# Hyena-mLSTM mixer, MLP, attention-pooling and expert-retrieval layers on 256 tokens

A Trainium2 kernel in Tile, and a series of changes to it. Each change is traced through the code, then its result is given.

The kernel carries 256 tokens of width 1024 through a Hyena and mLSTM mixer, a squared-ReLU MLP, an attention and pooling layer, and an expert retrieval layer. The weights in `A["ws"]` are loaded by DMA into `raw` tiles, split by ScalarE and by VectorE or GpSimd into `whi`/`wlo` pairs, and multiplied on TensorE as three matmuls per product. Beside this work `ada` loads 48 units of `A["ada"]`, eight for each of six vectors; each call first scales and adds the units loaded before, then loads new ones. `ada_sum` then sums a vector over the partitions with a matmul against `ones`. Buffers come from pools with a fixed number of slots per name, and a tile takes a slot that an earlier tile's last reader has released.

## The inputs

The reference program's inputs, by name, type and shape:

~~~text
x: float32 [1, 256, 1024]
norm_mix_pre: float32 [1024]
norm_mix_post: float32 [1024]
norm_mlp_pre: float32 [1024]
norm_mlp_post: float32 [1024]
w_in: float32 [1024, 3600]
b_gates: float32 [16]
conv_w: float32 [3, 2560]
conv_b: float32 [2560]
mlstm_norm_w: float32 [512]
hyena_norm_w: float32 [512]
filt_w1: float32 [33, 64]
filt_b1: float32 [64]
filt_w2: float32 [64, 64]
filt_b2: float32 [64]
filt_w3: float32 [64, 64]
filt_b3: float32 [64]
filt_w4: float32 [64, 2048]
filt_freq: float32 [3, 64]
filt_bias: float32 [2, 512]
w_out: float32 [1024, 1024]
w_mlp_in: float32 [1024, 4096]
w_mlp_out: float32 [4096, 1024]
c_2: float32 [1, 1024]
w_ada_2: float32 [1, 1024, 6144]
b_ada_2: float32 [1, 6144]
norm1_g_2: float32 [1, 1024]
w_in_2: float32 [1, 1024, 2048]
pool_w_2: float32 [1, 4, 128, 128]
pool_scale_2: float32 [1, 512]
w_out_2: float32 [1, 1024, 1024]
norm2_g_2: float32 [1, 1024]
peer_wq_2: float32 [1, 1024, 2048]
peer_subkeys_2: float32 [1, 2, 128, 128]
peer_u_2: float32 [1, 16384, 1024]
peer_v_2: float32 [1, 16384, 1024]
final_g_2: float32 [1024]
~~~

## The kernel

This version passes the check below. Parts that the changes do not touch are left out, as marked.

~~~python
import math
from contextlib import ExitStack
import numpy as np
import concourse.bass as bass
import concourse.tile as tile
from concourse import mybir
F32 = mybir.dt.float32
F32R = mybir.dt.float32r
I32 = mybir.dt.int32
U32 = mybir.dt.uint32
BF = mybir.dt.bfloat16
F16 = mybir.dt.float16
AF = mybir.ActivationFunctionType
OP = mybir.AluOpType
AX = mybir.AxisListType
S = 256
D = 1024
EPS = 1e-6
MAGIC = 12582912.0
RSQRT = (0.6758666038513184, 520012000.0, 1.6168338060379028, 2.0819191932678223, 1.9504718780517578)
NEG = -1e30
GATE = 32768.0
NBLK = 128
LEAD = 33
LAST = 3
SCRATCH = 44
_COLS = {}
# ... lines 28 to 36 left out
CHUNKS = (("conv", 10), ("mv", 2), ("mo", 2), ("wout", 4), ("w1", 16), ("w2", 16),
          ("qkvu", 8), ("wout2", 4), ("wq", 8))
def kernel_body(tc, A, out):
    nc = tc.nc
    V, SC, G, PE = nc.vector, nc.scalar, nc.gpsimd, nc.tensor
    PS = bass.MemoryType.PSUM
# ... lines 43 to 47 left out
    with ExitStack() as top:
        res = top.enter_context(tc.tile_pool(name="res", bufs=1))
        actp = top.enter_context(tc.tile_pool(name="actp", bufs=1))
        tiny = top.enter_context(tc.tile_pool(name="tiny", bufs=2))
        xstack = ExitStack()
        xp = xstack.enter_context(tc.tile_pool(name="xp", bufs=1))
        pacc = top.enter_context(tc.tile_pool(name="pacc", bufs=1, space=PS))
        rings = [3, 0, 0, 0]
        def cycle(i, names):
            rings[i] += 1
            return pacc.tile([128, 512], F32, name=names[rings[i] % len(names)])
        def bank():
            return cycle(1, [f"bank{i}" for i in range(rings[0])])
        def hbank():
            return cycle(2, ("acc0", "acc1"))
        def mbank():
            return cycle(3, ("acc2", "acc3", "bank3"))
        turn = [0]
        def aux():
            turn[0] += 1
            return pacc.tile([128, 512], F32, name=f"acc{turn[0] % 4}")
        x = [xp.tile([128, D], F32, name=f"x{t}") for t in range(2)]
        for t in range(2):
            nc.sync.dma_start(x[t], A["x"][t])
        cols = res.tile([128, colmap["all"][1]], F32, name="cols")
        nc.sync.dma_start(cols, A["cols"])
        cst = res.tile([128, 128], F32, name="cst")
        nc.sync.dma_start(cst, A["ident"])
        def col(name, i):
            a, _ = colmap[name]
            return cols[:, a + i:a + i + 1]
        ident = cst
        ones = res.tile([128, 128], F32, name="ones")
        V.memset(ones, 1.0)
        def rsqrt(dst, ss, n, scale):
            v = tiny.tile([128, 8], F32, name="rs_v")[:, :n]
            t = tiny.tile([128, 8], F32, name="rs_t")[:, :n]
            k, m, c1, c2, c3 = RSQRT
            V.tensor_scalar(v, ss, -k * scale if isinstance(scale, float) else scale, -k * EPS, op0=OP.mult, op1=OP.add)
            V.tensor_scalar(dst.bitcast(I32), v.bitcast(I32), -0.5, m, op0=OP.mult, op1=OP.add)
            def square():
                if n == 1:
                    V.scalar_tensor_tensor(t, dst, v, dst, op0=OP.mult, op1=OP.mult)
                else:
                    V.tensor_mul(t, dst, dst)
                    V.tensor_mul(t, t, v)
# ... lines 94 to 98 left out
        def sum_squares(src, scr):
            ss = tiny.tile([128, 3], F32, name="ss")
            if isinstance(src, (list, tuple)):
                for i in range(2):
                    SC.activation(scr[:, 512 * i:512 * i + 512], src[i], AF.Square, accum_out=ss[:, i:i + 1])
                V.tensor_add(ss[:, 2:3], ss[:, 0:1], ss[:, 1:2])
            else:
                SC.activation(scr, src, AF.Square, accum_out=ss[:, 2:3])
            return ss[:, 2:3]
        def row_rstd(src, scr):
            r = tiny.tile([128, 1], F32, name="rstd")
            rsqrt(r, sum_squares(src, scr), 1, 1.0 / D)
            return r
        def act_tile():
            act_tile.t = actp.tile([128, 8, 2, 256], F32R, name="act")
            return act_tile.t[:, :, 0, :], act_tile.t[:, :, 1, :]
# ... lines 115 to 124 left out
        def transposed_tile(src, t, hi, lo, scale, ks=range(8), reverse=False):
            ts = slice(t * 128, t * 128 + 128)
            for k0 in ks[::4]:
                p = bank()
                qs = {k: p[:, k % 4 * 128:k % 4 * 128 + 128] for k in range(k0, k0 + 4)}
                for k, q in qs.items():
                    PE.transpose(q, src[:, k * 128:k * 128 + 128], ident)
                for k, q in qs.items():
                    if reverse:
                        q = q[:, ::-1]
                    SC.activation(hi[:, k, ts], q, AF.Copy, scale=scale(k))
                    V.scalar_tensor_tensor(lo[:, k, ts], q, scale(k), hi[:, k, ts].bitcast(F32), op0=OP.mult,
                                           op1=OP.subtract)
        def bcast(name, t):
            a = A[name]
            nc.sync.dma_start(t, bass.AP(tensor=a.tensor, offset=a.offset, ap=[[0, 128], [1, a.shape[-1]]]))
            return t
        streams = ExitStack()
        raw = streams.enter_context(tc.tile_pool(name="raw", bufs=3, side="right"))
        whl = streams.enter_context(tc.tile_pool(name="whl", bufs=3, side="right"))
        more = ExitStack()
        whl2 = more.enter_context(tc.tile_pool(name="whl2", bufs=2, side="right"))
        ring = [0, [whl] * 3 + [whl2] * 2]
        rawring = [0, [raw] * 3]
        def load(name, i):
            pool = rawring[1][rawring[0] % len(rawring[1])]
            rawring[0] += 1
            r = pool.tile([128, 2048], F32, name="raw")
            nc.sync.dma_start(r, A["ws"][base[name] + i])
            return r
        def split(r, half, eng=V):
            pool = ring[1][ring[0] % len(ring[1])]
            ring[0] += 1
            h = pool.tile([128, 1024], F32R, name="whi")
            l = pool.tile([128, 1024], F32R, name="wlo")
            src = r[:, half * 1024:half * 1024 + 1024]
            SC.copy(h, src)
            eng.tensor_sub(l, src, h.bitcast(F32))
            return h, l
        def chunk(r, eng=(V, V)):
            hs = [split(r, 0, eng[0]), split(r, 1, eng[1])]
            def at(c, n):
                h, l = hs[c // 1024]
                c %= 1024
                return h[:, c:c + n], l[:, c:c + n]
            return at
        def mm3(o, lh, ll, rh, rl, start, stop):
            PE.matmul(o, ll, rh, start=start, stop=False)
            PE.matmul(o, lh, rl, start=False, stop=False)
            PE.matmul(o, lh, rh, start=False, stop=stop)
        def chan_pair(w, act):
            p, (hi, lo) = bank(), act
            for u in range(2):
                for k in range(8):
                    mm3(p[:, u * 256:u * 256 + 256], *w(k * 256 + u * 128, 128), hi[:, k, :], lo[:, k, :],
                        k == 0, k == 7)
            return p[:, :256], p[:, 256:]
        silc = xp.tile([128, 8], F32, name="silc")
        units = [0, 0]
        mods = {}
        g2keep = tc.dram_tile([128, D], F32, name="g2keep")
        def rada():
            units[1] += 1
            return ada.pools[units[1] % len(ada.pools)].tile([128, D], F32, name="rada")
        def ada(n):
            for v, k, r in ada.loaded:
                if k == 0:
                    mods[v] = (pm if v else xp).tile([128, D], F32, name=f"mod{v}")
                    G.memset(mods[v], 0.0)
                    nc.sync.dma_start(mods[v][0:1, :], A["b_ada"][:, v * D:v * D + D])
                tc.keep_in_program_order(SC.activation(r, r, AF.Copy, scale=silc[:, k:k + 1]))
                G.tensor_add(mods[v], mods[v], r)
            ada.loaded = []
            for _ in range(min(n, 48 - units[0])):
                r = rada()
                nc.sync.dma_start(r, A["ada"][units[0]])
                ada.loaded.append((*divmod(units[0], 8), r))
                units[0] += 1
        ada.loaded = []
        def ada_sum(v):
            m = mods[v]
            for n in range(2):
                p = bank()
                PE.matmul(p, ones, m[:, n * 512:n * 512 + 512], start=True, stop=True)
                SC.copy(m[:, n * 512:n * 512 + 512], p)
            if v in (1, 4):
                V.scalar_tensor_tensor(m, m, 1.0, bcast("norm1" if v == 1 else "norm2", rada()), op0=OP.add,
                                       op1=OP.mult)
        with ExitStack() as b1:
            p1 = b1.enter_context(tc.tile_pool(name="p1", bufs=1))
            s1 = b1.enter_context(tc.tile_pool(name="s1", bufs=2))
            yp = b1.enter_context(tc.tile_pool(name="yp", bufs=1))
            pas = ExitStack()
            pa = pas.enter_context(tc.tile_pool(name="pa", bufs=1))
            filt = ExitStack()
            p0 = filt.enter_context(tc.tile_pool(name="p0", bufs=1, side="right"))
            wgate = raw.tile([128, 2048], F32, name="raw")
            nc.sync.dma_start(wgate[:, :1024], A["wg"])
            hn = act_tile()
            scr = [p0.tile([128, D], F32, name=n) for n in ("ev", "od")]
# ... lines 225 to 228 left out
            g = p1.tile([128, 256], F32, name="g")
# ... lines 230 to 235 left out
            gf, ab, bc, cm, av = (p1.tile([64, 256], F32, name=n) for n in ("gf", "ab", "bc", "cm", "av"))
# ... lines 237 to 249 left out
            nm = p1.tile([64, 256], F32, name="ab")
            V.scalar_tensor_tensor(nm, bc, -1.0, cm, op0=OP.mult, op1=OP.subtract)
            V.tensor_scalar(cm, cm, -1.0, None, op0=OP.mult)
            aT = p1.tile([128, 2, 36], F32, name="aT")
            enm = p1.tile([128, 2, 36], F32, name="enm")
# ... lines 255 to 263 left out
            cv = {}
            tok = {}
            order = [("conv", j) for j in (4, 5, 0, 1, 2, 3)] + [("mv", 0), ("mv", 1)]
            order += [("conv", j) for j in range(6, 10)] + [("mo", 0), ("mo", 1)]
            ready = []
            def take(*which):
                for _ in range(2 - len(ready)):
                    if order:
                        ready.append((order[0], chunk(load(*order.pop(0)), (V, G))))
                at, w = ready.pop(0)
                assert at == which
                return w
            def conv_chunk(j):
                later = []
                w = take("conv", j)
                for u, p in enumerate(chan_pair(w, hn)):
                    i = 2 * j + u
                    first = pa.tile([128, 256], F32, name=f"cv{i}") if i < 8 else s1.tile([128, 256], F32, name="cvh")
                    SC.activation(first, p, AF.Identity, scale=col("cw1", i), bias=col("cb", i))
                    V.scalar_tensor_tensor(first[:, 1:], p[:, :255], col("cw0", i), first[:, 1:], op0=OP.mult,
                                           op1=OP.add)
                    if i < 8:
                        cv[i] = first
                        V.scalar_tensor_tensor(first[:, :255], p[:, 1:], col("cw2", i), first[:, :255], op0=OP.mult,
                                               op1=OP.add)
                        SC.activation(first, first, AF.Silu)
                        continue
                    r = s1.tile([128, 256], F32, name="cvr", bufs=4)
                    V.scalar_tensor_tensor(r[:, :128], p[:, 1:129], col("cw2", i), first[:, :128], op0=OP.mult,
                                           op1=OP.add)
                    V.scalar_tensor_tensor(r[:, 255:128:-1], p[:, 129:], col("cw2", i), first[:, 128:255],
                                           op0=OP.mult, op1=OP.add)
                    V.tensor_copy(r[:, 128:129], first[:, 255:])
                    grp, c = divmod(i - 8, 4)
                    if c == 0:
                        tok[grp] = p1.tile([128, 2, 512], F32, name=f"tok{grp % 2}")
                    later.append((grp, c, r))
                def tokens():
                    q = bank()
                    for u, (grp, c, r) in enumerate(later):
                        for t in range(2):
                            PE.transpose(q[:, (2 * u + t) * 128:(2 * u + t) * 128 + 128], r[:, t * 128:t * 128 + 128],
                                         ident)
                    grp, c, _ = later[0]
                    SC.copy(tok[grp][:, :, c * 128:c * 128 + 256].rearrange("p t (u c) -> p u t c", u=2),
                            q.rearrange("p (u t c) -> p u t c", u=2, t=2))
                return tokens
            def tok_major(name, evac):
                ps = [bank(), bank()]
                for c in range(2):
                    w = take(name, c)
                    for kk in range(4):
                        k = 4 * c + kk
                        for t in range(2):
                            s = slice(t * 128, t * 128 + 128)
                            mm3(ps[t], hn[0][:, k, s], hn[1][:, k, s], *w(kk * 512, 512), k == 0, k == 7)
                    if c == 1:
                        for t in range(2):
                            evac(t, ps[t])
                    yield
            hyf = p0.tile([64, 256 + 64 * 3 + 2048], F32, name="hyf")
            nc.sync.dma_start(hyf, A["hyf"])
            tok4 = conv_chunk(4)
            masks = p0.tile([128, 256], F32, name="kk")
            nc.sync.dma_start(masks, A["masks"])
            identb = p1.tile([128, 128], BF, name="identb")
            G.tensor_copy(identb, ident)
            maskb = p1.tile([128, 256], BF, name="maskb")
# ... lines 332 to 334 left out
            def sine(i):
                p = hbank()[:64, :256]
                PE.matmul(p, hyf[:, 256 + 64 * i:320 + 64 * i], prev[0], start=True, stop=True)
                arg = p0.tile([64, 256], F32, name="arg")
                V.tensor_scalar(arg, p, col("fb", i)[:64], col("freq", i)[:64], op0=OP.add, op1=OP.mult)
                kk = p0.tile([128, 256], F32, name="kk")[:64]
# ... lines 341 to 345 left out
                nh = p0.tile([64, 256], F32, name="nh")
# ... lines 347 to 349 left out
            fdft = p0.tile([128, 512], F32, name="fdft")
            nc.sync.dma_start(fdft, A["fdft"])
            window = p0.tile([128, 1024], F32, name="window")
            nc.sync.dma_start(window, A["window"])
            dft = p1.tile([128, 1024], F32, name="dft")
            nc.sync.dma_start(dft, A["dft"])
            def filters(o):
                ev, od = (p0.tile([128, 2, 512], F32, name=n) for n in ("ev", "od"))
                for t in range(2):
# ... lines 359 to 362 left out
                    kf, kb = (p0.tile([128, 512], F32, name=n) for n in ("kf", "kb"))
# ... lines 364 to 370 left out
                for i, src in enumerate((ev, od)):
# ... lines 372 to 375 left out
                    e = p0.tile([128, 512], F32, name="ek")
                    SC.copy(e, pe)
                    s0, s1_ = spec[o, 0, i], spec[o, 1, i] = [p1.tile([128, 512], F32, name=f"sp{o}{k}{i}")
                                                             for k in range(2)]
                    V.tensor_add(s0, e, po)
                    if i == 0:
                        V.tensor_sub(s1_, e, po)
                    else:
                        V.tensor_sub(s1_, po, e)
            sine(0)
# ... lines 386 to 397 left out
            filt.close()
            hy = ExitStack()
            pb_ = hy.enter_context(tc.tile_pool(name="pb", bufs=2, side="right"))
            ada.pools = [hy.enter_context(tc.tile_pool(name="ra", bufs=2, side="right"))]
            ada(1)
            def fold(z):
                sd = pb_.tile([128, 2, 512], F32, name="sd")
                V.tensor_add(sd[:, 0], z[:, 0], z[:, 1])
                V.tensor_sub(sd[:, 1], z[:, 0], z[:, 1])
                return sd
            def hyena(o, z):
                sd = fold(z)
                ab_ = pb_.tile([128, 2, 2, 512], F32, name="ab", bufs=1)
                for k in range(2):
                    up, um = hbank(), hbank()
                    PE.matmul(up, dft[:, k * 128:k * 128 + 128], sd[:, k], start=True, stop=True)
                    PE.matmul(um, dft[:, 256 + k * 128:384 + k * 128], sd[:, 1 - k], start=True, stop=True)
                    kc, ks = spec[o, k, 0], spec[o, k, 1]
                    for i, (ka, kb) in enumerate(((kc, ks), (ks, kc))):
                        t0, t1 = (pb_.tile([128, 512], F32, name=n) for n in ("t0", "t1"))
                        V.tensor_mul(t0, um, kb)
                        V.tensor_mul(t1, up, ka)
                        if i == 0:
                            V.tensor_add(ab_[:, k, 0], t1, t0)
                        else:
                            V.tensor_sub(ab_[:, k, 1], t0, t1)
                pA, pB = hbank(), hbank()
                for i, p in enumerate((pA, pB)):
                    for k in range(2):
                        m = 512 + (256 * (i ^ k)) + k * 128
                        PE.matmul(p, dft[:, m:m + 128], ab_[:, k, i ^ k], start=k == 0, stop=k == 1)
                yA = pb_.tile([128, 512], F32, name="yA", bufs=1)
                SC.copy(yA, pA)
                zz = pb_.tile([128, 2, 512], F32, name="sd")
                V.tensor_add(zz[:, 0], yA, pB)
                V.tensor_sub(zz[:, 1], yA, pB)
                return zz
            mv = [pa.tile([128, 4, 129], F32, name=f"mv{t}") for t in range(2)]
            mo = [pa.tile([128, 512], F32, name=f"mo{t}") for t in range(2)]
            for t in range(2):
                G.memset(mv[t][:, :, 128:], 1.0)
            for _ in tok_major("mv", lambda t, p: SC.copy(mv[t][:, :, :128], p.rearrange("p (h c) -> p h c", h=4))):
                pass
            blk = {(0, 0, 0): 0, (0, 0, 1): 128, (0, 1, 1): 256, (1, 0, 0): 0, (1, 1, 0): 128, (1, 1, 1): 256}
            yy = x
            def mlstm_weights(h):
                sp = mbank()
                for st in range(2):
                    PE.matmul(sp[:, st * 256:st * 256 + 256], cv[4 + h][:, st * 128:st * 128 + 128], cv[h],
                              start=True, stop=True)
                ws = []
                for d in range(2):
                    r = h + 32 * d
                    e = mbank()
                    sel = ident[:64, r:r + 1].to_broadcast([64, 128])
                    cols_of = ((0, 128, 0), (128, 384, 0)) if d else ((0, 256, 0), (256, 384, 128))
                    w = pa.tile([128, 384], F32, name="w", bufs=4)
                    for st, (a, b, t0) in enumerate(cols_of):
                        dg = 256 * st
                        PE.matmul(e[:, a:b], sel, cm[:, t0:t0 + b - a], start=True, stop=False)
                        PE.matmul(e[:, dg:dg + 128], identb, maskb[:, 128 * d:128 * d + 128], start=False, stop=True)
                        tc.keep_in_program_order(SC.activation(w[:, a:b], e[:, a:b], AF.Exp, bias=aT[:, st, r:r + 1]))
                        V.scalar_tensor_tensor(w[:, a:b], w[:, a:b], 128 ** -0.5,
                                               sp[:, st * 256 + t0:st * 256 + t0 + b - a], op0=OP.mult, op1=OP.mult)
                    ws.append(w)
                return ws
            def mlstm_heads(h, ws):
                hs = slice(h * 128, h * 128 + 128)
                for d in range(2):
                    r, w = h + 32 * d, ws[d]
                    nb = mbank()
                    for t in range(2):
                        st = [s for s in range(2) if (d, s, t) in blk]
                        for s in st:
                            c = blk[d, s, t]
                            PE.matmul(nb[:, t * 129:t * 129 + 129], w[:, c:c + 128], mv[s][:, h, :],
                                      start=s == st[0], stop=s == st[-1])
                    nv = nb[:, :258].rearrange("p (t c) -> p t c", t=2)
                    den = s1.tile([128, 2], F32, name="den")
                    SC.activation(den, nv[:, :, 128], AF.Abs)
                    V.tensor_max(den, den, enm[:, :, r])
                    V.reciprocal(den, den)
                    for t in range(2):
                        if d == 0:
                            SC.activation(yy[t][:, hs], nv[:, t, :128], AF.Copy, scale=den[:, t:t + 1])
                        else:
                            V.scalar_tensor_tensor(yy[t][:, hs], nv[:, t, :128], den[:, t:t + 1], yy[t][:, hs],
                                                   op0=OP.mult, op1=OP.add)
            tc.keep_in_program_order(SC.activation(enm, enm, AF.Exp))
            z = hyena(0, tok[0])
            w0 = mlstm_weights(0)
            tok6 = conv_chunk(6)
            ada(2)
            mlstm_heads(0, w0)
            w1 = mlstm_weights(1)
            tok7 = conv_chunk(7)
            ada(2)
            tok6()
            mlstm_heads(1, w1)
            w2 = mlstm_weights(2)
            tok8 = conv_chunk(8)
            ada(2)
            tok7()
            V.tensor_mul(z, z, tok[1])
            z = hyena(1, z)
            mlstm_heads(2, w2)
            w3 = mlstm_weights(3)
            tok9 = conv_chunk(9)
            ada(1)
            tok8()
            mlstm_heads(3, w3)
            gate = tok_major("mo", lambda t, p: SC.activation(mo[t], p, AF.Sigmoid))
            next(gate)
            tok9()
            for t in range(2):
                V.tensor_mul(z[:, t], z[:, t], tok[2][:, t])
                sq = pb_.tile([128, 512], F32, name="t0")
                SC.activation(sq, z[:, t], AF.Square)
                ss = s1.tile([128, 8], F32, name="hss")
                V.tensor_reduce(ss, sq.rearrange("p (g c) -> p g c", g=8), axis=AX.X, op=OP.add)
                rs = s1.tile([128, 8], F32, name="hrs")
                rsqrt(rs, ss, 8, 1.0 / 64)
                V.tensor_mul(yy[t][:, 512:].rearrange("p (h c) -> p h c", h=8),
                             z[:, t].rearrange("p (h c) -> p h c", h=8), rs[:, :, None].to_broadcast([128, 8, 64]))
            next(gate)
            ada(0)
            yt_ = yp.tile([128, 8, 2, 256], F32R, name="yt")
            yt = (yt_[:, :, 0, :], yt_[:, :, 1, :])
            for t in range(2):
                transposed_tile(yy[t], t, *yt, lambda k: col("ynorm", k), range(4, 8), t == 1)
            for t in range(2):
                hm = yy[t][:, :512]
                V.tensor_mul(hm, hm, mo[t])
                sq = pb_.tile([128, 512], F32, name="t0")
                ss = s1.tile([128, 4], F32, name="gss")
# ... lines 533 to 535 left out
                rs = s1.tile([128, 4], F32, name="grs")
# ... lines 537 to 539 left out
                transposed_tile(yy[t], t, *yt, lambda k: col("ynorm", k), range(4))
            hy.close()
            pas.close()
            pe = b1.enter_context(tc.tile_pool(name="pe", bufs=1))
# ... lines 544 to 546 left out
            pm = mid.enter_context(tc.tile_pool(name="pm", bufs=1, side="right"))
            xs = [pm.tile([128, D], F32, name=f"xs{t}") for t in range(2)]
            halves = [slice(n * 512, n * 512 + 512) for n in range(2)]
            def out_proj(name, act, order, late, eng=(V, V)):
                acc = [[pacc.tile([128, 512], F32, name=f"acc{2 * t + n}") for n in range(2)] for t in range(2)]
# ... lines 552 to 569 left out
            def sum_halves(src, keep=lambda ins: ins):
                ss = tiny.tile([128, 3], F32, name="ss")
                for n in range(2):
                    junk = pm.tile([128, 512], F32, name="junk", bufs=2)
# ... lines 574 to 576 left out
            def residual(t, acc, gain, lacks=None):
                ss = sum_halves(acc)
                for n, s in enumerate(halves):
                    if lacks is None:
                        V.tensor_mul(xs[t][:, s], acc[n], gain[:, s])
                    else:
                        V.scalar_tensor_tensor(xs[t][:, s], acc[n], lacks[0], gain[:, s], op0=OP.mult, op1=OP.mult)
                r = tiny.tile([128, 1], F32, name="rstd")
                rsqrt(r, ss, 1, 1.0 / D if lacks is None else lacks[1])
                for s in halves:
                    V.scalar_tensor_tensor(x[t][:, s], xs[t][:, s], r, x[t][:, s], op0=OP.mult, op1=OP.add)
            def tok_pairs(ws, act, space):
                turned = {}
                for t in range(2):
                    ts = slice(t * 128, t * 128 + 128)
                    for j, w in enumerate(ws):
# ... lines 593 to 595 left out
                        turned[j, t] = space(256)
                        SC.copy(turned[j, t], p)
                pairs = []
                for j in range(len(ws)):
# ... lines 600 to 606 left out
            gain = bcast("norm_mix_post", pe.tile([128, D], F32, name="gain"))
# ... lines 608 to 610 left out
            hm = act_tile()
            for t in range(2):
                residual(t, acc[t], gain)
                if t == 0:
                    ada_sum(0)
                transposed_tile(x[t], t, hm[0], hm[1], lambda k: col("mlp_pre", k))
        with ExitStack() as b2:
            p2 = b2.enter_context(tc.tile_pool(name="p2", bufs=1))
            raw2 = b2.enter_context(tc.tile_pool(name="raw2", bufs=2))
            rawring[1] = [raw] * 3 + [raw2] * 2
            ring[1] = [whl] * 3 + [whl2] * 2 + [b2.enter_context(tc.tile_pool(name="whl3", bufs=2))] * 2
            s2 = b2.enter_context(tc.tile_pool(name="s2", bufs=2))
            ada.pools = [b2.enter_context(tc.tile_pool(name="ra", bufs=6))]
            gain = bcast("norm_mlp_post", p2.tile([128, D], F32, name="gain"))
            lacks = []
            def first_rms():
                for t in range(2):
                    r, k = (p2.tile([128, 1], F32, name=f"{n}{t}") for n in ("la", "lk"))
                    rsqrt(r, sum_halves([x[t][:, s] for s in halves], tc.keep_in_program_order), 1, 1.0 / D)
                    V.tensor_mul(r, r, r)
                    V.scalar_tensor_tensor(k, r, -RSQRT[0] / D, r, op0=OP.mult, op1=OP.mult)
                    lacks.append((r, k))
            def relu2(pair):
                hs = []
                for u, p in enumerate(pair):
                    rl = s2.tile([128, 256], F32, name="relu")
                    SC.activation(rl, p, AF.Relu)
                    V.scalar_tensor_tensor(rl, p, 0.0, rl, op0=OP.max, op1=OP.mult)
                    hh = s2.tile([128, 256], F32R, name=f"hh{u}")
                    hl = s2.tile([128, 256], F32R, name=f"hl{u}")
                    SC.copy(hh, rl)
                    V.tensor_sub(hl, rl, hh.bitcast(F32))
                    hs.append((hh, hl))
                return hs
            hs = [relu2(p) for p in tok_pairs([chunk(load("w1", c), (G, G)) for c in range(2)], hm,
                                               lambda n: s2.tile([128, n], F32, name="turned", bufs=4))]
            acc = [[pacc.tile([128, 512], F32, name=f"acc{2 * t + n}") for n in range(2)] for t in range(2)]
            def w2_part(c, w, kk, t):
                s = slice(t * 128, t * 128 + 128)
                for n in range(2):
                    mm3(acc[t][n], hs[c][kk][0][:, s], hs[c][kk][1][:, s], *w(kk * 1024 + n * 512, 512),
                        c == 0 and kk == 0, c == 15 and kk == 1)
            ws2 = {}
            for c in range(16):
                if c == 14:
                    hs.append(relu2(chan_pair(chunk(load("w1", 15)), hm)))
                ws2[c] = chunk(load("w2", c), (V, V) if c else (G, G))
                if 0 < c < 14:
                    hs.append(relu2(chan_pair(chunk(load("w1", c + 1)), hm)))
                if c < 14:
                    for kk in range(2):
                        for t in range(2):
                            w2_part(c, ws2[c], kk, t)
                else:
                    for kk in range(2):
                        w2_part(c, ws2[c], kk, 0)
                if c == 1:
                    first_rms()
                ada(3 if c < 15 else 0)
                if c in (7, 10):
                    ada_sum(c // 3 - 1)
            for c in (14, 15):
                for kk in range(2):
                    w2_part(c, ws2[c], kk, 1)
            def modulated(i, t, h):
                r = tiny.tile([128, 1], F32, name="rstd")
                rsqrt(r, sum_halves([x[t][:, s] for s in halves]), 1, 1.0 / D)
                ts = slice(t * 128, t * 128 + 128)
                for n, s in enumerate(halves):
                    V.scalar_tensor_tensor(xs[t][:, s], x[t][:, s], r, mods[3 * i + 1][:, s], op0=OP.mult, op1=OP.mult)
                    V.tensor_add(xs[t][:, s], xs[t][:, s], mods[3 * i][:, s])
                    p = bank()
                    for k in range(4):
                        PE.transpose(p[:, k * 128:k * 128 + 128], xs[t][:, n * 512 + k * 128:n * 512 + k * 128 + 128],
                                     ident)
                    p = p.rearrange("p (k t) -> p k t", k=4)
                    SC.copy(h[0][:, 4 * n:4 * n + 4, ts], p)
                    V.tensor_sub(h[1][:, 4 * n:4 * n + 4, ts], p, h[0][:, 4 * n:4 * n + 4, ts].bitcast(F32))
            hn = act_tile()
            for t in range(2):
                residual(t, acc[t], gain, lacks[t])
                if t == 0:
                    ada_sum(3)
                    ada_sum(4)
                modulated(0, t, hn)
        rawring[1] = [raw] * 3
        ring[1] = [whl] * 3 + [whl2] * 2
        xkeep = [tc.dram_tile([128, D], F32, name=f"xkeep{t}") for t in range(2)]
        with ExitStack() as b3:
            p3 = b3.enter_context(tc.tile_pool(name="p3", bufs=1))
            s3 = b3.enter_context(tc.tile_pool(name="s3", bufs=2))
            dbias = p3.tile([128, 8, 384], F32, name="dbias")
            va = [p3.tile([128, 512], F32, name=f"va{t}") for t in range(2)]
            qk = [p3.tile([128, 256], F32, name=f"qk{i}") for i in range(8)]
            mt = [p3.tile([128, 8, 256], F32R, name="mt_" + n) for n in ("hi", "lo")]
            ps = [bank(), bank()]
            wv = [chunk(load("qkvu", 4 + c), (G, G)) for c in range(2)]
            for t in range(2):
                s = slice(t * 128, t * 128 + 128)
                for k in range(8):
                    mm3(ps[t], hn[0][:, k, s], hn[1][:, k, s], *wv[k // 4](k % 4 * 512, 512), k == 0, k == 7)
                SC.copy(va[t], ps[t])
            nc.sync.dma_start(dbias, A["dbias"])
            icnt = bcast("icnt", p3.tile([128, 1024], F32, name="icnt"))
            poolw = p3.tile([128, 4, 128], F32, name="poolw")
            nc.sync.dma_start(poolw, A["pool_w"])
            rings[0] = 2
            def among(names):
                turn[0] += 1
                return pacc.tile([128, 512], F32, name=names[turn[0] % len(names)])
# ... lines 721 to 730 left out
            def queries(j, eng):
                return halves_of(j, eng, lambda u, p: SC.copy(qk[2 * j + u], p))
            unit = {}
            def scores(t, hp, names):
                n = 128 * (t + 1)
                sp = [among(names) for _ in range(2)]
                sc = s3.tile([128, 2, 256], F32, name="sc", bufs=4)
                mx = s3.tile([128, 8], F32, name="mx", bufs=4)
# ... lines 739 to 753 left out
            def transposes(t, hp, names):
# ... lines 755 to 760 left out
                pT = s3.tile([128, 512], F32, name="pT")
                SC.copy(pT[:, :256 * n], tp[:, :256 * n])
                unit[t, hp] = pT
            def values(t, hp, po):
# ... lines 765 to 771 left out
            def mixed(t, a, po):
                v = po[:, t * 256:t * 256 + 256].rearrange("p (h t) -> p h t", h=2)
                o = [m[:, 2 * a:2 * a + 2, t * 128:t * 128 + 128] for m in mt]
                SC.copy(o[0], v)
                V.tensor_sub(o[1], v, o[0].bitcast(F32))
            md = {}
            def pooling(g, p):
                uu = s3.tile([128, 272], F32, name="uu")
                G.memset(uu[:, :16], 0.0)
                SC.copy(uu[:, 16:], p)
                cur = uu
                for lev in range(g + 1):
                    sh = 1 << lev
                    nx = s3.tile([128, 272], F32, name="win")
                    G.tensor_add(nx[:, 2 * sh - 1:], cur[:, 2 * sh - 1:], cur[:, sh - 1:272 - sh])
                    cur = nx
                md[g] = s3.tile([128, 256], F32, name="md")
                G.tensor_mul(md[g], cur[:, 16:], icnt[:, g * 256:g * 256 + 256])
                G.tensor_sub(md[g], md[g], uu[:, 16:])
            def pooled(g):
                if g % 2 == 0:
                    pooled.p = bank()
                p = pooled.p[:, g % 2 * 256:g % 2 * 256 + 256]
                PE.matmul(p, poolw[:, g, :], md[g], start=True, stop=True)
                SC.activation(mt[0][:, 4 + g, :], p, AF.Copy, scale=col("pool_scale", g))
                V.scalar_tensor_tensor(mt[1][:, 4 + g, :], p, col("pool_scale", g), mt[0][:, 4 + g, :].bitcast(F32),
                                       op0=OP.mult, op1=OP.subtract)
# ... lines 799 to 802 left out
            for j in range(2):
                fill += halves_of(6 + j, (V, G), lambda u, p, j=j: pooling(2 * j + u, p))
            names = {i: ("acc1", "acc2", "acc3", "bank2", "bank3")[0 if i < 8 else 3:] for i in range(16)}
            po = [pacc.tile([128, 512], F32, name="acc0"), None]
            parts = None
            todo = {i: [] for i in range(16)}
            for m in range(8):
                hp, t = divmod(m, 2)
                a, s1 = m // 4, m if m < 6 else m + 1
                todo[s1].append(lambda t=t, hp=hp, n=names[s1]: scores(t, hp, n))
                todo[s1 + 2].insert(0, lambda t=t, hp=hp, n=names[s1 + 2]: transposes(t, hp, n))
                todo[s1 + (3 if a == 0 else 4)].insert(0, lambda t=t, hp=hp, a=a: values(t, hp, po[a]))
                if hp % 2:
                    todo[s1 + (3 if a == 0 else 4)].insert(1, lambda t=t, a=a: mixed(t, a, po[a]))
            for g, i in enumerate((6, 7, 10, 11)):
                todo[i].append(lambda g=g: pooled(g))
            for i in range(16):
                if i < 8:
                    fill[i]()
                else:
                    if i == 8:
                        po[1] = bank()
                        parts = out_proj("wout2", mt, (2, 0, 3, 1), 2, (V, G))
                    acc = next(parts)
                for f in todo[i]:
                    f()
            ada_sum(5)
            nc.sync.dma_start(g2keep, mods[5])
            rings[0] = 4
            h = act_tile()
            for t in range(2):
                for n, s in enumerate(halves):
                    V.tensor_mul(xs[t][:, s], acc[t][n], mods[2][:, s])
                    V.tensor_add(x[t][:, s], x[t][:, s], xs[t][:, s])
                modulated(1, t, h)
# ... lines 838 to 842 left out
        with ExitStack() as b4:
            lp = b4.enter_context(tc.tile_pool(name="lp", bufs=1))
            wk = b4.enter_context(tc.tile_pool(name="wk", bufs=2))
            ex = b4.enter_context(tc.tile_pool(name="ex", bufs=4))
            exh = b4.enter_context(tc.tile_pool(name="exh", bufs=3))
            wt1 = lp.tile([128, SCRATCH, 256], F32, name="wt1")
            IJ = lp.tile([128, 2, 256], F16, name="IJ")
            GP = lp.tile([128, 2, 256], F16, name="GP")
            iotaj = lp.tile([128, 128, 4], F16, name="iotaj")
# ... lines 852 to 854 left out
            def scratch(n, dtype=F32):
                v = room[0][:, room[1]:room[1] + n]
                room[1] += n
                assert room[1] <= SCRATCH * 256
                return v if dtype is F32 else v.bitcast(dtype)
            iota16 = scratch(128, BF).rearrange("p (a s) -> p a s", a=16)
            G.iota(iota16, pattern=[[1, 16], [0, 16]], base=0, channel_multiplier=0,
# ... lines 862 to 866 left out
            def against_keys(j, pair):
                for u, p in enumerate(pair):
                    SC.copy(qts[(2 * j + u) % 4], p)
                def products():
                    for u in range(2):
# ... lines 872 to 875 left out
                        for t in (1, 0):
                            SC.copy(key_scores[t][:, c, :], sp[:, t * 128:t * 128 + 128])
                return products
            blocks = {name: A[name].rearrange("(b p) d -> b p d", p=128) for name in ("ut", "v")}
            def stream(name, i, eng):
                r = ex.tile([128, D], F32, name="exr")
                nc.sync.dma_start(r, blocks[name][i])
                h = exh.tile([128, D], F32R, name="exh")
                SC.copy(h, r)
                l = exh.tile([128, D], F32R, name="exl")
                eng.tensor_sub(l, r, h.bitcast(F32))
# ... lines 887 to 897 left out
            wt0 = b4.enter_context(tc.tile_pool(name="wtp", bufs=1)).tile([128, NBLK - SCRATCH, 256], F32, name="wt0")
            wts = ((wt0, 0, NBLK - SCRATCH), (wt1, NBLK - SCRATCH, NBLK))
            def block(i):
                return wt0[:, i, :] if i < NBLK - SCRATCH else wt1[:, i - NBLK + SCRATCH, :]
            sv, si, sif, tv, tp, ge, gate, m, d, gt, z = (
                scratch(n, ty) for n, ty in ((256, F32), (256, U32), (128, BF), (128, F32), (128, U32), (128, F32),
# ... lines 904 to 972 left out
            def gate_parts(t0, src):
                V.tensor_copy(GP[:, 0, t0:t0 + 128], src)
                V.tensor_sub(gt, src, GP[:, 0, t0:t0 + 128])
                V.tensor_copy(GP[:, 1, t0:t0 + 128], gt)
            gps = ExitStack()
            gp = gps.enter_context(tc.tile_pool(name="gp", bufs=2, side="right"))
            def expert_in(i, eng, n):
# ... lines 980 to 987 left out
                if n:
                    f = wk.tile([128, 256], F32, name="f")[:, :n]
                    SC.activation(f, p[:, :n], AF.Gelu)
                    V.tensor_mul(w[:, :n], w[:, :n], f)
            def scatter(t0, n):
                oij = gp.tile([128, 2, 128, 4], F16, name="oij")
                og = gp.tile([128, 2, 128, 4], F16, name="og")
# ... lines 995 to 1005 left out
                for w, b0, b1 in wts:
                    b = min(max(b0, n), b1)
                    if b < b1:
                        SC.copy(w[:, b - b0:, c], pv[:, b:b1, :])
                    if b > b0:
                        V.tensor_mul(w[:, :b - b0, c], w[:, :b - b0, c], pv[:, b0:b, :])
            todo, groups = (s for t in (1, 0) for s in retrieve(t)), 0
            for i in range(NBLK):
                expert_in(i, G if (i % 4 if i < LEAD else i % 3 == 1) else V, 4 * groups)
                if i < LEAD:
                    for _ in range(-(-66 // LEAD)):
# ... lines 1017 to 1024 left out
            fin_p = b4.enter_context(tc.tile_pool(name="fin", bufs=1, side="right"))
            fin = bcast("final_g", fin_p.tile([128, D], F32, name="fin"))
            g2 = fin_p.tile([128, D], F32, name="g2")
            nc.sync.dma_start(g2, g2keep)
            xt = [fin_p.tile([128, D], F32, name=f"xt{t}") for t in range(2)]
# ... lines 1030 to 1033 left out
            y = [[pacc.tile([128, 512], F32, name=f"acc{2 * a + n}") for n in range(2)] for a in range(2)]
            def gated(i):
                h, l = stream("v", i, V)
                w = ws[:, i % 8]
                SC.copy(w[:, 0], block(i))
                V.tensor_sub(w[:, 1], block(i), w[:, 0].bitcast(F32))
                return h, l, w
            def add_up(i, parts, t, n):
                h, l, w = parts
                ts, s = slice(t * 128, t * 128 + 128), slice(n * 512, n * 512 + 512)
                mm3(y[t][n], w[:, 0, ts], w[:, 1, ts], h[:, s], l[:, s], i == 0, i == NBLK - 1)
# ... lines 1045 to 1054 left out
            for t in range(2):
                o = ex.tile([128, D], F32, name="exr")
# ... lines 1057 to 1062 left out
                r = tiny.tile([128, 1], F32, name="rstd")
                rsqrt(r, ss, 1, 1.0 / D)
                for n, s in enumerate(halves):
                    if n:
                        SC.activation(o[:, s], o[:, s], AF.Copy, scale=r)
                    else:
                        V.tensor_scalar(o[:, s], o[:, s], r, None, op0=OP.mult)
                    (nc.scalar if n else nc.sync).dma_start(out[0, t * 128:t * 128 + 128, s], o[:, s])
# ... lines 1071 to 1104 left out
def kernel(**inputs):
    import concourse.bacc as _bacc
    from concourse.bass_utils import run_bass_kernel_spmd as _run
    I = {k: np.asarray(v) for k, v in inputs.items()}
    f = np.float32
    def kcols(w, c0, n):
        return w[:, c0:c0 + n].reshape(8, 128, n).transpose(1, 0, 2)
    def krows(w, kk):
        n = w.shape[0] // (128 * kk)
        return list(w.reshape(n, kk, 128, w.shape[1]).transpose(0, 2, 1, 3))
# ... lines 1115 to 1160 left out
    args = {k: nc.dram_tensor("in_" + k, v.shape, mybir.dt.from_np(v.dtype), kind="ExternalInput").ap()
            for k, v in arrays.items()}
    out = nc.dram_tensor("out_0_dram", (1, 256, 1024), F32, kind="ExternalOutput").ap()
# ... lines 1164 to 1168 left out
~~~

## The check

Each version is built for the chip and then run in the instruction-level simulator with its race detector on. The run must end, and the outputs must be finite and agree with the reference within bounds. A version can fail by a data race (a PSUM bank conflict among them), a semaphore race, a deadlock, NaN or inf, wrong values, a read of memory that it has not written, or a refusal by the build. The simulator fills memory that was never written with NaN and refuses most reads of bytes that still belong to an earlier tile. Tile gives a tile its slot at its first write; tiles of one tag take their slots in the order in which the code first writes them, while other ready work may be reordered; a deadlock over slots is found when the kernel is built.

## Change 1, to the kernel above

~~~diff
--- before.py
+++ after.py
@@ -618,7 +618,6 @@
             p2 = b2.enter_context(tc.tile_pool(name="p2", bufs=1))
             raw2 = b2.enter_context(tc.tile_pool(name="raw2", bufs=2))
             rawring[1] = [raw] * 3 + [raw2] * 2
-            ring[1] = [whl] * 3 + [whl2] * 2 + [b2.enter_context(tc.tile_pool(name="whl3", bufs=2))] * 2
             s2 = b2.enter_context(tc.tile_pool(name="s2", bufs=2))
             ada.pools = [b2.enter_context(tc.tile_pool(name="ra", bufs=6))]
             gain = bcast("norm_mlp_post", p2.tile([128, D], F32, name="gain"))
@@ -666,9 +665,10 @@
                         w2_part(c, ws2[c], kk, 0)
                 if c == 1:
                     first_rms()
-                ada(3 if c < 15 else 0)
-                if c in (7, 10):
-                    ada_sum(c // 3 - 1)
+                if 0 < c < 15:
+                    ada(3)
+                if c in (6, 9, 12):
+                    ada_sum(c // 3 - 2)
             for c in (14, 15):
                 for kk in range(2):
                     w2_part(c, ws2[c], kk, 1)
@@ -694,7 +694,6 @@
                     ada_sum(4)
                 modulated(0, t, hn)
         rawring[1] = [raw] * 3
-        ring[1] = [whl] * 3 + [whl2] * 2
         xkeep = [tc.dram_tile([128, D], F32, name=f"xkeep{t}") for t in range(2)]
         with ExitStack() as b3:
             p3 = b3.enter_context(tc.tile_pool(name="p3", bufs=1))
~~~

The change drops the `whl3` pool so that weight splits rotate over `whl` and `whl2` alone, runs `ada(3)` only for `c` from 1 to 14, and calls `ada_sum` for vectors 0, 1 and 2 inside the loop. Two things are to be checked: whether `mods[0]` is summed over partitions exactly once, and whether every tile in `ada.loaded` is added to its `mods[v]` before `ada_sum(v)`.

In the first block `ada(1)`, three `ada(2)` and `ada(1)` load 1 + 6 + 1 = 8 units, and `ada(0)` adds the last one. `ada_sum(0)` after the first `residual` therefore works on a whole `mods[0]`. Its matmul is `lhsT.T @ rhs` (the Trainium skill, "TensorE: Matmul & The Clock Gate"), so with `ones` every row of `m` receives the sum over 128 partitions. At `c == 6` the new line gives `6 // 3 - 2`, which is 0. `ada_sum(0)` then sums 128 equal rows, and `mods[0]` becomes 128 times the shift. `modulated(0, t, hn)` adds that to every token.

In the loop, `c` from 1 to 13 loads 39 units, which brings `units[0]` to 47. At `ada_sum(1)` 32 units are added and 16 are needed; at `ada_sum(2)` 41 are added and 24 are needed. `c == 14` loads unit 47, and `c == 15` makes no call, so that unit of `mods[5]` is left in `ada.loaded`. This second fault is met later, because `mods[5]` is first summed in the third block.

Verdict: it gives wrong values.

Result: the version gave wrong values.

~~~text
output 0 (1, 256, 1024): relative error 8.728e-01 (under 2e-2 is asked for); farthest at (0, 220, 234): -0.6259361505508423 for 7.047004222869873
~~~

## Change 2, to the kernel above

~~~diff
--- before.py
+++ after.py
@@ -618,7 +618,6 @@
             p2 = b2.enter_context(tc.tile_pool(name="p2", bufs=1))
             raw2 = b2.enter_context(tc.tile_pool(name="raw2", bufs=2))
             rawring[1] = [raw] * 3 + [raw2] * 2
-            ring[1] = [whl] * 3 + [whl2] * 2 + [b2.enter_context(tc.tile_pool(name="whl3", bufs=2))] * 2
             s2 = b2.enter_context(tc.tile_pool(name="s2", bufs=2))
             ada.pools = [b2.enter_context(tc.tile_pool(name="ra", bufs=6))]
             gain = bcast("norm_mlp_post", p2.tile([128, D], F32, name="gain"))
@@ -694,7 +693,6 @@
                     ada_sum(4)
                 modulated(0, t, hn)
         rawring[1] = [raw] * 3
-        ring[1] = [whl] * 3 + [whl2] * 2
         xkeep = [tc.dram_tile([128, D], F32, name=f"xkeep{t}") for t in range(2)]
         with ExitStack() as b3:
             p3 = b3.enter_context(tc.tile_pool(name="p3", bufs=1))
~~~

The change removes the `whl3` pool, so `split` rotates over the five buffers of `whl` and `whl2` throughout the second block. Two things are to be checked: whether five `whi`/`wlo` pairs suffice while `ws2[14]` and `ws2[15]` wait for their late `w2_part` calls, and whether `ring[0]` keeps picking pools in the order their slots free up on entering and leaving `b2`.

Each `chunk` makes two splits. `c == 14` splits `w1` 15, read by the `chan_pair` on that line, then `ws2[14]`; `c == 15` splits only `ws2[15]`. Numbered r to r+5, the two `ws2` chunks are r+2 to r+5, and only r+5 returns to the place of r, which `chan_pair` has read. Four pairs of five wait for the late `w2_part` calls. In the middle trips `ws2[c]` and `w1` `c + 1` also make four, and split n follows split n-5, whose matmuls all stand earlier in the code. The first half of `w1` `c + 1`, for example, follows the second half of `ws2[c - 1]`, read one trip before.

`ring[1]` now stays `[whl] * 3 + [whl2] * 2` while `ring[0]` grows by one. Any five splits in a row ask `whl` three times and `whl2` twice, matching `bufs=3` and `bufs=2` at any phase. Entering, the second split of `ws2[0]` follows the first half of `w1` 0, used in `tok_pairs`. Leaving, the four splits of `wv` follow `w1` 15, `ws2[14]` twice and `ws2[15]`, all with earlier readers.

Verdict: it passes the check.

Result: the version passed the check.

## Change 3, on top of change 2

~~~diff
--- before.py
+++ after.py
@@ -189,7 +189,7 @@
         def ada(n):
             for v, k, r in ada.loaded:
                 if k == 0:
-                    mods[v] = (pm if v else xp).tile([128, D], F32, name=f"mod{v}")
+                    mods[v] = pm.tile([128, D], F32, name=f"mod{v}")
                     G.memset(mods[v], 0.0)
                     nc.sync.dma_start(mods[v][0:1, :], A["b_ada"][:, v * D:v * D + D])
                 tc.keep_in_program_order(SC.activation(r, r, AF.Copy, scale=silc[:, k:k + 1]))
@@ -296,7 +296,7 @@
                     V.tensor_copy(r[:, 128:129], first[:, 255:])
                     grp, c = divmod(i - 8, 4)
                     if c == 0:
-                        tok[grp] = p1.tile([128, 2, 512], F32, name=f"tok{grp % 2}")
+                        tok[grp] = p1.tile([128, 2, 512], F32, name=f"tok{grp}")
                     later.append((grp, c, r))
                 def tokens():
                     q = bank()
@@ -398,8 +398,6 @@
             filt.close()
             hy = ExitStack()
             pb_ = hy.enter_context(tc.tile_pool(name="pb", bufs=2, side="right"))
-            ada.pools = [hy.enter_context(tc.tile_pool(name="ra", bufs=2, side="right"))]
-            ada(1)
             def fold(z):
                 sd = pb_.tile([128, 2, 512], F32, name="sd")
                 V.tensor_add(sd[:, 0], z[:, 0], z[:, 1])
@@ -487,23 +485,19 @@
             z = hyena(0, tok[0])
             w0 = mlstm_weights(0)
             tok6 = conv_chunk(6)
-            ada(2)
             mlstm_heads(0, w0)
             w1 = mlstm_weights(1)
             tok7 = conv_chunk(7)
-            ada(2)
             tok6()
             mlstm_heads(1, w1)
             w2 = mlstm_weights(2)
             tok8 = conv_chunk(8)
-            ada(2)
             tok7()
             V.tensor_mul(z, z, tok[1])
             z = hyena(1, z)
             mlstm_heads(2, w2)
             w3 = mlstm_weights(3)
             tok9 = conv_chunk(9)
-            ada(1)
             tok8()
             mlstm_heads(3, w3)
             gate = tok_major("mo", lambda t, p: SC.activation(mo[t], p, AF.Sigmoid))
@@ -520,7 +514,6 @@
                 V.tensor_mul(yy[t][:, 512:].rearrange("p (h c) -> p h c", h=8),
                              z[:, t].rearrange("p (h c) -> p h c", h=8), rs[:, :, None].to_broadcast([128, 8, 64]))
             next(gate)
-            ada(0)
             yt_ = yp.tile([128, 8, 2, 256], F32R, name="yt")
             yt = (yt_[:, :, 0, :], yt_[:, :, 1, :])
             for t in range(2):
@@ -611,8 +604,6 @@
             hm = act_tile()
             for t in range(2):
                 residual(t, acc[t], gain)
-                if t == 0:
-                    ada_sum(0)
                 transposed_tile(x[t], t, hm[0], hm[1], lambda k: col("mlp_pre", k))
         with ExitStack() as b2:
             p2 = b2.enter_context(tc.tile_pool(name="p2", bufs=1))
@@ -665,9 +656,10 @@
                         w2_part(c, ws2[c], kk, 0)
                 if c == 1:
                     first_rms()
-                ada(3 if c < 15 else 0)
-                if c in (7, 10):
-                    ada_sum(c // 3 - 1)
+                if c < 15:
+                    ada(3)
+                if c in (6, 9, 12):
+                    ada_sum(c // 3 - 2)
             for c in (14, 15):
                 for kk in range(2):
                     w2_part(c, ws2[c], kk, 1)
@@ -697,6 +689,7 @@
         with ExitStack() as b3:
             p3 = b3.enter_context(tc.tile_pool(name="p3", bufs=1))
             s3 = b3.enter_context(tc.tile_pool(name="s3", bufs=2))
+            ada.pools = [b3.enter_context(tc.tile_pool(name="ra", bufs=2))]
             dbias = p3.tile([128, 8, 384], F32, name="dbias")
             va = [p3.tile([128, 512], F32, name=f"va{t}") for t in range(2)]
             qk = [p3.tile([128, 256], F32, name=f"qk{i}") for i in range(8)]
@@ -774,18 +767,18 @@
                 V.tensor_sub(o[1], v, o[0].bitcast(F32))
             md = {}
             def pooling(g, p):
-                uu = s3.tile([128, 272], F32, name="uu")
-                G.memset(uu[:, :16], 0.0)
-                SC.copy(uu[:, 16:], p)
+                uu = s3.tile([128, 256], F32, name="uu")
+                SC.copy(uu, p)
                 cur = uu
                 for lev in range(g + 1):
                     sh = 1 << lev
-                    nx = s3.tile([128, 272], F32, name="win")
-                    G.tensor_add(nx[:, 2 * sh - 1:], cur[:, 2 * sh - 1:], cur[:, sh - 1:272 - sh])
+                    nx = s3.tile([128, 256], F32, name="win")
+                    SC.copy(nx[:, :sh], cur[:, :sh])
+                    G.tensor_add(nx[:, sh:], cur[:, sh:], cur[:, :256 - sh])
                     cur = nx
                 md[g] = s3.tile([128, 256], F32, name="md")
-                G.tensor_mul(md[g], cur[:, 16:], icnt[:, g * 256:g * 256 + 256])
-                G.tensor_sub(md[g], md[g], uu[:, 16:])
+                G.tensor_mul(md[g], cur, icnt[:, g * 256:g * 256 + 256])
+                G.tensor_sub(md[g], md[g], uu)
             def pooled(g):
                 if g % 2 == 0:
                     pooled.p = bank()
@@ -824,6 +817,8 @@
                     acc = next(parts)
                 for f in todo[i]:
                     f()
+                if i in (0, 3, 6, 9):
+                    ada(1)
             ada_sum(5)
             nc.sync.dma_start(g2keep, mods[5])
             rings[0] = 4
~~~

The change moves all `ada` work into the second and third blocks, keeps every `mods` tile in `pm`, gives each `tok` group its own tag, and rewrites `pooling` without zero padding. Two things are to be checked: whether every `rada` tile in `ada.loaded` is read while its pool is still open, and whether each `win` level equals the padded trailing sum, including its first `sh` columns.

`c` from 0 to 14 loads 45 units, and `c == 15` makes no `ada` call. Units 42, 43 and 44 stay in `ada.loaded`, and their readers are first written by `ada(1)` at `i == 0`, after `b2` has closed its `ra`. `p3` opens on the stack that `b2` left, so `SC.copy(va[t], ps[t])` must wait for `b2`'s bytes, which those three tiles keep. Their release needs `tc.keep_in_program_order(SC.activation(r, r, AF.Copy, scale=silc[:, k:k + 1]))`, which keeps its place on ScalarE behind that copy. Each waits for the other.

The rest piles up. `ps` holds its one-slot banks, so the next accumulation into the same bank waits. Its two splits and the next three keep the three `whl` and two `whl2` slots, and three `raw` tiles wait behind them. Units 45 and 46 hold both slots of the new `ra`, and unit 47 at `i == 6` gets none.

In `pooling`, `sh` is 1, 2, 4, 8. The first `sh` columns are copied, which equals adding the old zero padding, so the sums agree.

Verdict: it deadlocks.

Result: the version deadlocked.

~~~text
DeadlockException: Deadlock detected!
Tile rada_4668 (needed by I-4669, InstDMACopy from kernel.py::200) is waiting for a slot of tag 'rada' (without tag= or offset=, a tile's tag is its name) of pool 'ra' (bufs=2); all of that tag's slots are held by rada_4328, rada_4474.
Tile bank1_4159 (needed by I-4160, InstMatmult from kernel.py::172) is waiting for a slot of tag 'bank1' (without tag= or offset=, a tile's tag is its name) of pool 'pacc' (bufs=1); all of that tag's slots are held by bank1_4072.
Tile whi_4278 (needed by I-4280, InstTensorCopy from kernel.py::161) is waiting for a slot of tag 'whi' (without tag= or offset=, a tile's tag is its name) of pool 'whl' (bufs=3); all of that tag's slots are held by whi_4151, whi_4155, whi_4212.
[cut]
~~~

## Change 4, to the kernel above

~~~diff
--- before.py
+++ after.py
@@ -487,11 +487,9 @@
             z = hyena(0, tok[0])
             w0 = mlstm_weights(0)
             tok6 = conv_chunk(6)
-            ada(2)
             mlstm_heads(0, w0)
             w1 = mlstm_weights(1)
             tok7 = conv_chunk(7)
-            ada(2)
             tok6()
             mlstm_heads(1, w1)
             w2 = mlstm_weights(2)
~~~

The change deletes the two `ada(2)` calls that follow `conv_chunk(6)` and `conv_chunk(7)`, leaving their units to later `ada` calls. Two things are to be checked: whether all eight units of `mods[0]` are accumulated before `ada_sum(0)` runs beside `residual`, and whether the `ada` calls of the `c` loop complete `mods[1]` to `mods[5]` before each one's `ada_sum`.

The first block is left with `ada(1)`, `ada(2)` after `conv_chunk(8)`, `ada(1)` after `conv_chunk(9)` and `ada(0)`. They load 1 + 2 + 1 = 4 units, and `ada(0)` adds the fourth. When `ada_sum(0)` follows the first `residual`, `mods[0]` holds units 0 to 3 of its eight, and the matmul with `ones` spreads the sum of that half over every row.

In the `c` loop `c == 0` loads units 4, 5 and 6, and the next two trips add units 4 to 7. Their `k` is not 0, so `G.tensor_add(mods[v], mods[v], r)` puts them on the already summed tile. Row p then carries only its own partition's share of units 4 to 7. No second sum over partitions follows in the loop, and `modulated(0, t, hn)` adds a shift that is wrong and differs from row to row.

The other vectors are whole. After the call at `c`, 4 + 3c units are added: 25 at `ada_sum(1)` for 16 needed, 34 at `ada_sum(2)` for 24. `c == 14` loads the last two, and `ada(0)` at `c == 15` adds them before vectors 3, 4 and 5 are summed.

Verdict: it gives wrong values.

Result: the version gave wrong values.

~~~text
output 0 (1, 256, 1024): relative error 3.388e-02 (under 2e-2 is asked for); farthest at (0, 229, 541): -5.295745849609375 for -4.617029666900635
~~~

## Change 5, on top of change 2

~~~diff
--- before.py
+++ after.py
@@ -611,15 +611,13 @@
             hm = act_tile()
             for t in range(2):
                 residual(t, acc[t], gain)
-                if t == 0:
-                    ada_sum(0)
                 transposed_tile(x[t], t, hm[0], hm[1], lambda k: col("mlp_pre", k))
         with ExitStack() as b2:
             p2 = b2.enter_context(tc.tile_pool(name="p2", bufs=1))
             raw2 = b2.enter_context(tc.tile_pool(name="raw2", bufs=2))
             rawring[1] = [raw] * 3 + [raw2] * 2
             s2 = b2.enter_context(tc.tile_pool(name="s2", bufs=2))
-            ada.pools = [b2.enter_context(tc.tile_pool(name="ra", bufs=6))]
+            ada.pools = [b2.enter_context(tc.tile_pool(name="ra", bufs=4))]
             gain = bcast("norm_mlp_post", p2.tile([128, D], F32, name="gain"))
             lacks = []
             def first_rms():
~~~

The change removes the `ada_sum(0)` call after the first `residual` and cuts the `ra` pool of the second block from six buffers to four. Two things are to be checked: whether `mods[0]` holds the sum over partitions in every row when `modulated(0, t, hn)` adds it, and whether four `ra` slots cover three loaded tiles plus the `bcast` tile of `ada_sum` without deadlock.

`SC.activation(r, r, AF.Copy, scale=silc[:, k:k + 1])` scales each partition of a unit by its own factor, and `G.tensor_add` adds it row by row. After eight units, row p of `mods[0]` holds partition p's part of the product, and row 0 also holds `b_ada`. Only the matmul with `ones` in `ada_sum` turns these 128 parts into one vector repeated in every row. The remaining calls name vectors 1 and 2 in the loop, 3 and 4 after `residual`, and 5 in the third block. `V.tensor_add(xs[t][:, s], xs[t][:, s], mods[3 * i][:, s])` with `i` 0 therefore adds to token row p one part of 128 in place of the full shift, and the bias reaches row 0 alone.

Each `ada(3)` writes the readers of the loaded tiles before it asks for at most three new ones, so at most three of the four slots are live after it. `ada_sum(1)` at `c == 7` asks for one more through `bcast`, making four, and its reader is the same statement. `ada_sum(4)` runs with no loaded tile left. Four slots hold, and the fault is the unsummed shift.

Verdict: it gives wrong values.

Result: the version gave wrong values.

~~~text
output 0 (1, 256, 1024): relative error 5.020e-02 (under 2e-2 is asked for); farthest at (0, 240, 646): 0.7547857165336609 for 1.6480368375778198
~~~
